# A change to a kernel

A Trainium2 kernel in raw Bass. Each change is traced through the code before it is run; then its result is given, and at the end why.

## The inputs

From the reference program:

~~~python
D_MODEL = 1024
BATCH = 1
SEQ = 256
DEPTH = 1
POOL_WIDTH = D_MODEL // 2
POOL_WINDOWS = (2, 4, 8, 16)
N_POOL_GROUPS = len(POOL_WINDOWS)
POOL_GROUP = POOL_WIDTH // N_POOL_GROUPS
N_HEADS = 8
HEAD_DIM = 64
ATTN_WIDTH = N_HEADS * HEAD_DIM
MOBA_BLOCK = 256
MOBA_TOPK = 3
Q_CHUNK = 32
D_FF = 4 * D_MODEL
N_BRANCHES = 2
IN_WIDTH = POOL_WIDTH + 3 * ATTN_WIDTH + N_BRANCHES * D_MODEL
EPS = 1e-6
NEG = -1e30
DEPTH_2 = 2
MIX_WIDTH = D_MODEL
CONV_WIDTH = MIX_WIDTH // 2
ATT_WIDTH = MIX_WIDTH - CONV_WIDTH
N_ATT_HEADS = ATT_WIDTH // HEAD_DIM
N_CONV_GROUPS = CONV_WIDTH // HEAD_DIM
CONV_K = 3
N_MEM = 256
N_XHEADS = 4
XHEAD_DIM = D_MODEL // N_XHEADS
D_FF_2 = 2816
Q_BLOCK = 128
IN_COLS = 3 * CONV_WIDTH + 3 * ATT_WIDTH + N_ATT_HEADS
SPLITS = [CONV_WIDTH, 2 * CONV_WIDTH, 3 * CONV_WIDTH,
          3 * CONV_WIDTH + ATT_WIDTH, 3 * CONV_WIDTH + 2 * ATT_WIDTH,
          3 * CONV_WIDTH + 3 * ATT_WIDTH]
_drawn_inputs = setup_inputs
def setup_inputs(seed=0):
    out = dict(first_inputs(seed))
    for name, value in second_inputs(seed + 1).items():
        if name != "x":
            out[name + "_2"] = value
    return out
def setup_inputs(seed=0):
    import zlib
    import numpy as np
    out = dict(_drawn_inputs(seed))
    spreads = {}
    factors = {'b_gate': 8.0,
     'pool_scale': 2.986,
     'norm_mix_post': 2.843,
     'norm_mlp_pre': 3.272,
     'norm_mlp_post': 3.352,
     'g_xattn_2': 7.108,
     'g_mem_2': 4.807}
    for name, (base, spread) in spreads.items():
        noise = np.random.default_rng([zlib.crc32(name.encode()), seed]).standard_normal(out[name].shape)
        drawn = base * np.exp(spread * noise) if base else spread * noise
        out[name] = __import__('jax').numpy.asarray(drawn.astype(out[name].dtype))
    for name, factor in factors.items():
        out[name] = (out[name] * factor).astype(out[name].dtype)
    return out
~~~

## The kernel

This version passes the check below. Parts that the changes do not touch are left out, as marked.

~~~python
from contextlib import ExitStack
import numpy as np
import concourse.bass as bass
from concourse import mybir
F32 = mybir.dt.float32
F32R = mybir.dt.float32r
ALU = mybir.AluOpType
ACT = mybir.ActivationFunctionType
AX = mybir.AxisListType
P = 128
D = 1024
S = 256
TOK = S // P
KT = D // P
# ... lines 15 to 17 left out
XH, XDH = 4, 256
POOL_WINDOWS = (2, 4, 8, 16)
LAYERS = 2
EPS = 1e-6
NEG = -1e30
# ... lines 23 to 29 stand in the diff
B1_IN, B1_BRANCH, B1_OUT = 16, 4, 8 // 2
B1_FB = 8
B1_MLP = 4 * B1_FB
B1_UNITS = B1_IN + B1_BRANCH + B1_OUT + B1_MLP
FB = 11
# ... lines 35 to 40 left out
C_MIXPRE, C_MLPPRE, C_PSCALE, C_B1 = 0, 8, 16, 20
L_FFN1, L_MIX, L_MEM, L_XAT, L_FFN2, L_CONV, L_ATT, L_WCONV, L_BF, L_COLS = 0, 8, 16, 24, 32, 40, 44, 48, 60, 68
B1_PE = ["pool_mean", "pool_mix", "S0", "PT0", "PV0", "S1", "PT1", "PV1", "S2", "PT2",
         "PV2", "S3", "PT3", "PV3", "To"]
B1_ACT = ["p", "ypT_hi", "v", "exp0", "exp1", "exp2", "exp3",
# ... lines 46 to 52 stand in the diff
         "oT_hi", "V1", "xqT0", "xexp0", "xexp1", "xexp2", "xexp3", "PX2", "PX3"]
L_DVE = ["inv_sq", "qT", "bcol", "kT", "f_lo", "f_hi", "f", "fabs", "logf", "cum", "cT", "pad", "soft0", "rinv0", "PT0", "zcs", "u", "O0", "soft1",
         "rinv1", "PT1", "O1", "soft2", "rinv2", "PT2", "cv0", "KT0", "O2", "soft3", "zbs", "cv1", "rinv3", "PT3",
         "cv2", "y", "ycT_lo", "O3", "KT1", "oT_lo", "ysum", "V0", "ssq", "resconv", "xqT1", "xqT2",
         "xm0", "xneg0", "xm1", "xneg1", "xr0", "xn0", "xm2", "xneg2", "xr1", "xn1", "PX0", "xm3", "xneg3", "xr2", "xn2", "PX1",
         "xr3", "xn3"]
class Steps:
    def __init__(self, sem, names):
        self.sem, self.names, self.at = sem, names, 0
        assert len(set(names)) == len(names), names
    def upto(self, name, layer=0):
        return layer * len(self.names) + self.names.index(name) + 1
# ... lines 65 to 70 left out
def program(nc, x, mem, stream, cols, consts, sel, poolmat, poolw, gate_bias, post_gain, final_gain, out):
    with ExitStack() as ctx:
        def sb(name, shape, dt=F32):
            return ctx.enter_context(nc.sbuf_tensor(name, shape, dt))
        def sem(name):
            return ctx.enter_context(nc.semaphore(name))
        def tiles2(ap):
            return ap.rearrange("p (k n) -> p k n", k=2)
        res = sb("res", [P, TOK, D])
# ... lines 80 to 85 left out
        ident = cst[:, 0:P]
        negdist = cst[:, P:P + TRI]
        mask = cst[:, P + TRI:P + 2 * TRI]
        upto = cst[:, P + 2 * TRI:P + 2 * TRI + S]
        sel_r = sb("sel_r", [P, HEADS, P], F32R)
        ones = sb("ones", [P, 2])
        consts2 = sb("consts2", [P, 4, 2])
        colsA = sb("colsA", [P, C_B1 + LAYERS * L_COLS])
        colsL = sb("colsL", [P, L_COLS])
        gfin = sb("gfin", [P, D])
        scratch = sb("scratch", [P, D])
        stat = sb("stat", [P, 6, 6])
# ... lines 98 to 100 left out
        part = sb("part", [P, 4])
# ... lines 102 to 110 left out
        Pb = sb("Pb", [P, 4, 512])
# ... lines 112 to 117 left out
        Vx = sb("Vx", [P, TOK, D])
# ... lines 119 to 128 left out
        gate_sum, gate_act, up_sum, hid = (tiles2(Pb[:, i, :]) for i in range(4))
# ... lines 130 to 140 left out
        pw = Pb[:, 0, :].rearrange("p (g n) -> p g n", g=4)
        alibi = [accT[:, :, :].rearrange("p c n -> p (c n)"), pmat]
        m_tok = Pb[:, :, :].rearrange("p a n -> p (a n)").rearrange("p (t n) -> p t n", t=TOK)
        gpost = qk_tok[:, :, :, :].rearrange("p a t n -> p (a t n)")
        relu = Pb[:, 0:2, :]
        up_whole, up_part = PTb[:, 0:2, :], PTb[:, 2:4, :]
        sq = Pb[:, 2:4, :].rearrange("p a (k n) -> p (a k) n", k=2)
        sel_in = Vx[:, 0, :].rearrange("p (h n) -> p h n", h=HEADS)
        out_tok = Vx
        ps = ctx.enter_context(nc.psum_tensor("ps", [P, 8, 512], F32))
# ... lines 151 to 153 left out
        ident_in, cst_in, cols_in, pool_in, gbias_in, mem_in, gpost_in, gfin_in, out_sem = (
            sem(n) for n in ("ident_in", "cst_in", "cols_in", "pool_in", "gbias_in", "mem_in", "gpost_in", "gfin_in", "out_sem"))
# ... lines 156 to 161 left out
        quarter_ready = sem("quarter_ready")
        res_ready = sem("res_ready")
        turn_T = sem("turn_T")
        turn_hi, turn_lo = sem("turn_hi"), sem("turn_lo")
# ... lines 166 to 172 stand in the diff
                             "hid_ready", "hid_hi", "hid_lo"))
        half_done, half_crossed, half_summed, relu_ready, sq_ready, sq_hi, sq_lo = (
            sem(n) for n in ("half_done", "half_crossed", "half_summed", "relu_ready", "sq_ready", "sq_hi", "sq_lo"))
        inv_T, inv_ready = sem("inv_T"), sem("inv_ready")
# ... lines 177 to 187 stand in the diff
            return l * NST + (ST_LAYER + i)
        def rs(tile, t):
            return stat[:, tile, 4 + t:5 + t]
        def res_of(l, i):
            return l * PER_LAYER_RES + (8 + 4 * i + 4)
# ... lines 193 to 218 left out
        def _(sp):
# ... lines 220 to 227 left out
            for half in range(2):
                cs = slice(half * 512, half * 512 + 512)
                sp.dma_start(res[:, :, cs], x[:, :, cs]).then_inc(x_in[half], 16)
# ... lines 231 to 256 left out
        def _(pe):
# ... lines 258 to 262 left out
            def wide(r3, c, part, banks, tiles=None, first=False):
# ... lines 264 to 267 left out
                if first:
                    for wait, x_, w, start, stop in ((lambda k: pe.wait_ge(*((first_hi, k + 1) if k < 3 else (unit_hi, 1))),
# ... lines 270 to 273 left out
                        for k in range(4):
                            wait(k)
                            for t in range(TOK):
                                last = mm(ps[:, banks[t], :], x_[:, k, t * P:(t + 1) * P], w[:, k, :], start and k == 0, stop)
                    last.then_inc(unit_used, 1)
                    return
                for k in range(4):
                    kk = 4 * part + k
                    if tiles is not None and kk % 2 == 0:
                        pe.wait_ge(turn_lo, tiles + kk // 2 + 1)
                    for t in range(TOK):
                        hi, lo = xT_hi[:, kk, t * P:(t + 1) * P], xT_lo[:, kk, t * P:(t + 1) * P]
                        mm(ps[:, banks[t], :], hi, wh[:, k, :], kk == 0, False)
                        mm(ps[:, banks[t], :], hi, wl[:, k, :], False, False)
                        last = mm(ps[:, banks[t], :], lo, wh[:, k, :], False, kk == 7)
# ... lines 289 to 324 left out
            def flipped(r3, c, part, banks, tiles=None, half_sem=None):
# ... lines 326 to 330 left out
                def out(f):
                    return ps[:, banks[f // 2], (f % 2) * S:(f % 2) * S + S]
                def hi_passes(k, f):
                    kk = 4 * part + k
                    mm(out(f), wh[:, k, tile(f)], xT_hi[:, kk, :], kk == 0 and f % 2 == 0, False)
                    return mm(out(f), wl[:, k, tile(f)], xT_hi[:, kk, :], False, kk == KT - 1 and f % 2 == 1)
                def one(k, f):
                    kk = 4 * part + k
# ... lines 339 to 343 left out
                if part == 0:
# ... lines 345 to 366 left out
            def merged(r3, c, part, b, tiles=None, half_sem=None, between=None):
# ... lines 368 to 372 left out
                def some(ks, fs):
                    for k in ks:
                        kk = 4 * part + k
# ... lines 376 to 378 left out
                    for k in ks:
                        kk = 4 * part + k
# ... lines 381 to 383 left out
                if part == 0:
# ... lines 385 to 406 left out
            def inv_turn(stat_i, tile=T_FFN, bank=4):
                pe.wait_ge(rstd, rstd_done(stat_i))
                for t in range(TOK):
                    last = nc.tensor.transpose(ps[:, bank, t * P:(t + 1) * P],
                                               rs(tile, t).to_broadcast([P, P]), ident)
                last.then_inc(inv_T, 1)
            def turn(src, banks, wait=None):
                for k in range(KT):
                    if wait is not None:
                        wait(k)
                    for t in range(TOK):
                        last = nc.tensor.transpose(ps[:, banks[k // 2], (k % 2) * S + t * P:(k % 2) * S + (t + 1) * P],
                                                   src[:, t, k * P:(k + 1) * P], ident)
                    if k % 2 == 1:
                        last.then_inc(turn_T, 1)
            def turn_half(src, banks, k0):
                for k in range(4):
                    for t in range(TOK):
# ... lines 425 to 430 stand in the diff
                        rows = slice(e * DH, e * DH + DH)
                        last = mm(ps[:, 4 + e, o0:o0 + nk], qT[rows, hp, t * P:(t + 1) * P], kT[rows, hp, 0:nk],
                                  t == 0, not forget and t == 1)
                if forget:
                    for e in range(2):
# ... lines 436 to 438 left out
            def prob_turn(hp):
                for e in range(2):
                    for b in range(3):
                        last = nc.tensor.transpose(ps[:, 4 + e, b * P:(b + 1) * P],
                                                   Pb[:, 2 * (hp % 2) + e, b * P:(b + 1) * P], ident)
# ... lines 444 to 453 left out
            A, B, N, U = (0, 1), (2, 3), (4, 5, 6, 7), (0, 1, 2, 3)
            BB = lambda n: b_dve.upto(n)
            pe.wait_ge(set_ready, 2)
            warm(WARM_X)
            pe.wait_ge(ident_in, 16)
            turn(res, N, wait=lambda k: pe.wait_ge(x_in[k // 4], 16))
            warm(WARM_FIRST)
            wide(0, 0, 0, A, tiles=0, first=True)
            wide(0, 1, 1, A, tiles=0)
            inv_turn(ST_X)
            flipped(0, 2, 0, B)
            pe.wait_ge(b_act.sem, b_act.upto("p"))
# ... lines 466 to 475 left out
            pe.wait_ge(b_dve.sem, BB("yT"))
# ... lines 477 to 480 left out
            pe.wait_ge(b_dve.sem, BB("qT"))
            wide(0, 6, 0, B)
            wide(0, 7, 1, B)
            for i in range(8):
                hp = i // 2
                if i == 2:
                    pe.wait_ge(b_act.sem, b_act.upto("v"))
                if i == 0:
                    pe.wait_ge(b_dve.sem, BB("kT"))
                if i in (4, 6):
                    pe.wait_ge(b_dve.sem, BB(f"gate{hp - 2}"))
                wide(0, 8 + i, i % 2, (A, B)[hp % 2])
                if i % 2 == 0:
                    if hp:
                        pe.wait_ge(b_dve.sem, BB(f"PT{hp - 1}"))
                        values(hp - 1).then_inc(b_pe.sem, b_pe.one(f"PV{hp - 1}"))
                    scores(hp, False).then_inc(b_pe.sem, b_pe.one(f"S{hp}"))
                else:
                    pe.wait_ge(b_act.sem, b_act.upto(f"exp{hp}"))
                    prob_turn(hp).then_inc(b_pe.sem, b_pe.one(f"PT{hp}"))
            pe.wait_ge(b_dve.sem, BB("gate3"))
            def values3():
                pe.wait_ge(b_dve.sem, BB("PT3"))
                values(3).then_inc(b_pe.sem, b_pe.one("PV3"))
            tall(0, 16, 0, 0, True, False, sT_hi, sT_lo, between=values3)
            pe.wait_ge(b_dve.sem, BB("O3"))
            turn_half(o_tok, (6, 7), 0).then_inc(b_pe.sem, b_pe.one("To"))
            tall(0, 17, 2, 0, False, True, sT_hi, sT_lo)
            pe.wait_ge(b_dve.sem, BB("oT_lo"))
            tall(0, 18, 4, 4, True, False, sT_hi, sT_lo)
            tall(0, 19, 6, 4, False, True, sT_hi, sT_lo)
            turn(m_tok, (0, 1, 2, 3), wait=lambda k: pe.wait_ge(b_dve.sem, BB("mh0" if k < 4 else "mh1")))
# ... lines 513 to 519 stand in the diff
                    merged(r3, c + 1, 1, 4, tiles, half_done, norm_rows)
                    return
                if j == 1:
                    pe.wait_ge(inv_ready, 3)
                else:
# ... lines 525 to 532 left out
            def norm_rows():
                inv_turn(ST_NORM1, bank=0)
                inv_turn(ST_MEM, T_MEM, 1)
# ... lines 536 to 544 left out
            warm(WARM_NORM)
            pe.wait_ge(set_ready, 3)
            with pe.Fori(0, LAYERS) as l:
                def ffn(which, base):
                    L3 = l * (LAYER // 3)
# ... lines 550 to 556 stand in the diff
                            merged(r3, c, 0, 4, tiles)
                            merged(r3, c + 1, 1, 4, tiles, gate_done,
                                   lambda: inv_turn(in_layer(l, (ST_FFN1, ST_FFN2)[which]), bank=0))
                            return
                        if j == 1 and isinstance(jr, int):
# ... lines 562 to 578 left out
                    down(L3, base + FFN - 1, 0, FB - 1, stop=True, k0=2)
                def wait_act(n):
                    pe.wait_ge(l_act.sem, l_act.upto(n, l))
                def wait_dve(n):
                    pe.wait_ge(l_dve.sem, l_dve.upto(n, l))
# ... lines 584 to 590 stand in the diff
                inv_turn(in_layer(l, ST_MIX), T_MIX, 6)
                flipped(L3, m0 + 2, 0, B)
                flipped(L3, m0 + 3, 1, B)
                pe.wait_ge(unit_lo, upto_unit(L3, m0 + 4))
                for k in range(KT):
# ... lines 596 to 627 left out
                turn(mem_tok, (6, 7, 2, 3), wait=mem_wait)
# ... lines 629 to 655 left out
                wait_dve("ycT_lo")
                wait_dve("oT_lo")
                tall(L3, m0 + 21, 0, 4, True, False, sT_hi, sT_lo)
                tall(L3, m0 + 22, 2, 4, False, True, sT_hi, sT_lo)
                wait_dve("ssq")
# ... lines 661 to 667 stand in the diff
                flipped(L3, m0 + 27, 0, B)
                l_pe.one("XQ2")
                flipped(L3, m0 + 28, 1, B, half_sem=l_pe.sem)
                def x_scores(h):
# ... lines 672 to 680 left out
                def x_turn(h):
                    wait_dve(f"xn{h}")
                    for m in range(2):
                        for t in range(TOK):
                            last = nc.tensor.transpose(ps[:, 4 + h, m * S + t * P:m * S + (t + 1) * P],
                                                       Pb[:, h, t * S + m * P:t * S + (m + 1) * P], ident)
                    last.then_inc(l_pe.sem, l_pe.one(f"PX{h}"))
                def x_values(h):
# ... lines 689 to 696 left out
                    last.then_inc(turn_T, 1)
# ... lines 698 to 716 left out
        def _(act):
            copy, square, exp = ACT.Copy, ACT.Square, ACT.Exp
# ... lines 719 to 723 left out
            def turn_round(before, banks, gain):
                for b in range(BT):
                    act.wait_ge(turn_T, before + b + 1)
                    if gain is None:
                        last = nc.scalar.activation(xT_hi[:, 2 * b:2 * b + 2, :], tiles_of(banks[b]), copy)
                    else:
                        for k in (2 * b, 2 * b + 1):
                            last = nc.scalar.activation(xT_hi[:, k, :], tiles_of(banks[b])[:, k % 2, :], copy,
                                                        scale=gain[:, k:k + 1])
                    last.then_inc(turn_hi, 1)
            def squares(src, tile, before):
                for t in range(TOK):
                    if t or not isinstance(before, int) or before:
                        act.wait_ge(sums, before + t)
                    ap = src(t)
                    out_ = scratch[:, 0:ap.free_size()]
                    if len(ap.shape) == 3:
                        out_ = out_.rearrange("p (a n) -> p a n", a=ap.shape[1])
                    nc.scalar.activation(out_, ap, square, accum_out=stat[:, tile, t:t + 1]).then_inc(sums, 1)
            def product_squares(i, last_unit, before):
                for q in range(4):
                    if q < 3:
                        act.wait_ge(quarter_ready, 3 * i + q + 1)
# ... lines 747 to 753 stand in the diff
                    h = 2 * hp + e
                    for t, (o0, nk) in enumerate(((0, P), (P, S))):
                        pr = Pb[:, 2 * (hp % 2) + e, o0:o0 + nk]
                        last = nc.scalar.activation(pr, pr, exp, scale=-1.0, bias=soft[:, 0, 8 * t + h:8 * t + h + 1],
                                                    accum_out=soft[:, 1, 8 * t + h:8 * t + h + 1])
                return last
            A, B, N, U = (0, 1), (2, 3), (4, 5, 6, 7), (0, 1, 2, 3)
            res_t = lambda t: res[:, t, :]
            def used(r3, c):
                act.wait_ge(unit_used, upto_unit(r3, c))
            def projected(banks, dst, tile):
                for t in range(TOK):
                    last = nc.scalar.activation(dst(t), ps[:, banks[t], :], copy, scale=rs(tile, t))
# ... lines 767 to 769 left out
            def wait_pe1(n):
                act.wait_ge(b_pe.sem, b_pe.upto(n))
            def wait_dve1(n):
                act.wait_ge(b_dve.sem, b_dve.upto(n))
            def did1(ins, n):
                ins.then_inc(b_act.sem, b_act.one(n))
            act.wait_ge(set_ready, 1)
            nc.scalar.activation(scratch[:, 0:2], ones[:], copy).then_inc(table_ready, 1)
            act.wait_ge(cols_in, 16)
            turn_round(0, N, colsA[:, C_MIXPRE:C_MIXPRE + KT])
# ... lines 780 to 785 left out
            squares(res_t, T_FFN, 0)
# ... lines 787 to 789 left out
            act.wait_ge(rstd, rstd_done(ST_X))
            did1(projected(A, lambda t: p_tok[:, t, :], T_FFN), "p")
# ... lines 792 to 799 left out
            for g in range(4):
                last = nc.scalar.activation(sT_hi[:, g, :], ps[:, 4 + g // 2, (g % 2) * S:(g % 2) * S + S], copy,
                                            scale=colsA[:, C_PSCALE + g:C_PSCALE + g + 1])
            did1(last, "ypT_hi")
# ... lines 804 to 807 left out
            did1(projected(B, lambda t: v_tok[:, t, :], T_FFN), "v")
            round_unit(0, 10)
            for hp in range(PAIRS):
                round_unit(0, 11 + 2 * hp)
                wait_dve1(f"soft{hp}")
                did1(probs(hp), f"exp{hp}")
                round_unit(0, 12 + 2 * hp)
            for i in range(4):
                wait_dve1(f"gate{i}")
                did1(nc.scalar.activation(gates[i], gates[i], ACT.Sigmoid), f"sig{i}")
            wait_pe1("To")
            did1(nc.scalar.activation(sT_hi[:, 4:8, :], ps[:, 6:8, :].rearrange("p b (k n) -> p (b k) n", k=2), copy), "oT_hi")
            act.dma_start(gpost, post_gain).then_inc(gpost_in, 16)
# ... lines 821 to 829 left out
            turn_round(2 * BT, U, colsA[:, C_MLPPRE:C_MLPPRE + KT])
            c0 = B1_UNITS - B1_MLP
            round_unit(0, c0 + 2)
            squares(res_t, T_FFN, 8)
# ... lines 834 to 873 left out
            with act.Fori(0, LAYERS) as l:
                L3 = l * (LAYER // 3)
                def wait_pe(n):
                    act.wait_ge(l_pe.sem, l_pe.upto(n, l))
                def wait_dve(n):
                    act.wait_ge(l_dve.sem, l_dve.upto(n, l))
                def did(ins, n):
                    ins.then_inc(l_act.sem, l_act.one(n))
                def ffn(which, base):
# ... lines 883 to 887 left out
                    turn_round(turns_before(l, 0 if which == 0 else 5), U, g)
                    round_unit(L3, base + 2)
                    squares(res_t, T_FFN, sums_of(l, (0, 4)[which]) - 2)
# ... lines 891 to 928 left out
                        round_unit(L3 + j, base + 7)
                    round_unit(L3, base + FFN - 1)
                    gate_crossing(0, FB - 1)
                    gate(0, FB - 1)
                    up_crossing(L3, base + FFN - 4, 0, FB - 1)
# ... lines 934 to 940 stand in the diff
                def unit(i):
                    round_unit(L3, m0 + i)
                turn_round(turns_before(l, 1), N, colsL[:, L_MIX:L_MIX + KT])
                unit(2)
                squares(res_t, T_MIX, sums_of(l, 1) - 2)
# ... lines 946 to 953 left out
                did(nc.scalar.activation(f_exp[0:HEADS], f_abs[0:HEADS], exp, scale=-1.0), "fexp")
                act.wait_ge(l_act.sem, l_act.upto("fexp", l))
# ... lines 956 to 958 left out
                did(projected(A, lambda t: v_tok[:, t, :], T_MIX), "v")
# ... lines 960 to 985 left out
                for c in range(4):
                    last = nc.scalar.activation(sT_hi[:, c, :], accT[:, c, :], copy, scale=colsL[:, L_CONV + c:L_CONV + c + 1])
                did(last, "yc_hi")
                did(nc.scalar.activation(ysq, accT[:, :, :], square), "ysq")
                unit(19)
                wait_pe("To")
                for c in range(4):
                    last = nc.scalar.activation(sT_hi[:, 4 + c, :], ps[:, 4 + c // 2, (c % 2) * S:(c % 2) * S + S], copy,
                                                scale=colsL[:, L_ATT + c:L_ATT + c + 1])
# ... lines 995 to 1003 left out
                turn_round(turns_before(l, 3), N, colsL[:, L_XAT:L_XAT + KT])
# ... lines 1005 to 1008 left out
                did(nc.scalar.activation(xqT[:, 0:4, :], two_banks(0), copy, scale=XDH ** -0.5), "xqT0")
                unit(29)
                unit(30)
                act.wait_ge(rstd, rstd_done(in_layer(l, ST_XAT)))
                for h in range(XH):
                    wait_dve(f"xneg{h}")
                    for t in range(TOK):
                        last = nc.scalar.activation(Pb[:, h, t * S:(t + 1) * S], ps[:, h, t * S:(t + 1) * S], exp,
                                                    scale=rs(T_XAT, t), bias=xmax[:, 1, 2 * h + t:2 * h + t + 1],
# ... lines 1018 to 1027 left out
            for t in range(TOK):
                act.wait_ge(res_ready, res_of(LAYERS, -1) - 1 + t)
                act.wait_ge(sums, sums_of(LAYERS, 0) - 2 + t)
                nc.scalar.activation(scratch[:], res[:, t, :], square, accum_out=stat[:, T_XAT, t:t + 1]).then_inc(sums, 1)
            act.wait_ge(fin_gain, 1)
            act.wait_ge(rstd, rstd_done(ST_LAYER + LAYERS * NST))
            nc.scalar.activation(out_tok[:, 0, :], out_tok[:, 0, :], copy, scale=rs(T_XAT, 0)).then_inc(fin_ready[0], 1)
        @block.vector
        def _(dve):
            sub, mul, add, mx = ALU.subtract, ALU.mult, ALU.add, ALU.max
# ... lines 1038 to 1042 left out
            def rest(dst, src, hi, gain=None):
                if gain is None:
                    return nc.vector.tensor_tensor(dst, src, hi.bitcast(F32), sub)
                return stt(out=dst, in0=src, scalar=gain, in1=hi.bitcast(F32), op0=mul, op1=sub)
            def turn_rest(before, banks, gain):
                for b in range(BT):
                    dve.wait_ge(turn_hi, before + b + 1)
                    if gain is None:
                        last = rest(xT_lo[:, 2 * b:2 * b + 2, :], tiles_of(banks[b]), xT_hi[:, 2 * b:2 * b + 2, :])
                    else:
                        for k in (2 * b, 2 * b + 1):
                            last = rest(xT_lo[:, k, :], tiles_of(banks[b])[:, k % 2, :], xT_hi[:, k, :], gain[:, k:k + 1])
# ... lines 1055 to 1057 left out
            def projected(banks, dst, tile):
                for t in range(TOK):
                    last = nc.vector.tensor_scalar(dst(t), ps[:, banks[t], :], rs(tile, t), None, mul)
                return last
            def maxima(hp, bias):
                for e in range(2):
                    h = 2 * hp + e
                    for t, (o0, nk) in enumerate(((0, P), (P, S))):
                        last = nc.vector.tensor_tensor_reduce(
                            out=Pb[:, 2 * (hp % 2) + e, o0:o0 + nk], in0=ps[:, 4 + e, o0:o0 + nk],
                            in1=bias(e)[:, o0:o0 + nk], scale=-1.0, scalar=BIG, op0=add, op1=ALU.min,
# ... lines 1069 to 1077 left out
            def values_out(hp):
                for t in range(TOK):
                    o = o_tok[:, t, hp * P:(hp + 1) * P].rearrange("p (e d) -> p e d", e=2)
                    r = rinv[:, 8 * t + 2 * hp:8 * t + 2 * hp + 2].unsqueeze(2).to_broadcast([P, 2, DH])
                    last = nc.vector.tensor_tensor(o, ps[:, 4 + t, TRI:512].rearrange("p (e d) -> p e d", e=2), r, mul)
                return last
            A, B, N, U = (0, 1), (2, 3), (4, 5, 6, 7), (0, 1, 2, 3)
            def wait_pe1(n):
                dve.wait_ge(b_pe.sem, b_pe.upto(n))
            def wait_act1(n):
                dve.wait_ge(b_act.sem, b_act.upto(n))
            def wait_own1(n):
                dve.wait_ge(b_dve.sem, b_dve.upto(n))
            def did1(ins, n):
                ins.then_inc(b_dve.sem, b_dve.one(n))
# ... lines 1093 to 1099 left out
            turn_rest(0, N, colsA[:, C_MIXPRE:C_MIXPRE + KT])
# ... lines 1101 to 1114 left out
            did1(nc.vector.tensor_copy(yT, two_banks(6)), "yT")
            used(0, 3)
            did1(stt(out=qT, in0=two_banks(2), scalar=DH ** -0.5, in1=over(inv_row, 4), op0=mul, op1=mul), "qT")
# ... lines 1118 to 1121 left out
            did1(last, "ypT_lo")
            rest_unit(0, 7)
            used(0, 5)
            did1(nc.vector.tensor_tensor(kT, two_banks(0), over(inv_row, 4), mul), "kT")
# ... lines 1126 to 1129 left out
            for hp in range(PAIRS):
                wait_pe1(f"S{hp}")
                if hp:
                    did1(values_out(hp - 1), f"O{hp - 1}")
                dve.wait_ge(alibi_ready, hp + 1)
                did1(maxima(hp, lambda e: alibi[hp % 2][:, e * TRI:(e + 1) * TRI]), f"soft{hp}")
                rest_unit(0, 11 + 2 * hp)
                used(0, 9 + 2 * hp)
                if hp == 0:
                    dve.wait_ge(sums, 4)
                for t in range(TOK):
                    last = stt(out=gates[hp][:, t, :], in0=ps[:, (A, B)[hp % 2][t], :], scalar=rs(T_FFN, t),
                               in1=gbias[:, hp * 512:(hp + 1) * 512], op0=mul, op1=add)
                did1(last, f"gate{hp}")
                wait_act1(f"exp{hp}")
                did1(inverse_sums(hp), f"rinv{hp}")
                wait_pe1(f"PT{hp}")
                did1(probs_T(hp), f"PT{hp}")
# ... lines 1148 to 1150 left out
            did1(values_out(3), "O3")
            wait_act1("oT_hi")
            did1(rest(sT_lo[:, 4:8, :], two_banks(6), sT_hi[:, 4:8, :]), "oT_lo")
# ... lines 1154 to 1156 left out
            for half in range(2):
                for t in range(TOK):
                    last = nc.vector.tensor_tensor(m_tok[:, t, half * 512:half * 512 + 512], gates[half][:, t, :],
                                                   ps[:, 2 * half + t, :], mul)
            did1(last, "m1")
            rest_unit(0, 20)
            wait_own1("m1")
            for q in range(4):
                half, t = divmod(q, TOK)
# ... lines 1166 to 1169 left out
                did1(nc.vector.tensor_tensor(PTb[:, q, :], gates[2 + half][:, t, :], ps[:, 4 + q, :], mul), f"m2q{q}")
                wait_own1(f"m2q{q}")
                mq = m_tok[:, t, half * 512:half * 512 + 512]
                last = nc.vector.tensor_tensor(mq, mq, PTb[:, q, :], add)
                if t == 1:
                    did1(last, f"mh{half}")
# ... lines 1176 to 1195 stand in the diff
            rest_unit(0, c0 + 2)
            rest_unit(0, c0 + 3)
            def half_in(jr, j, half, b=0):
                dve.wait_ge(half_crossed, 2 * (jr + j) + half + 1)
                nc.vector.tensor_tensor(tiles2(up_whole[:, half, :]), main_of(b + 2 * half), tiles2(up_part[:, half, :]),
                                        add).then_inc(half_summed, 1)
            def squared(jr, j):
                if j or not isinstance(jr, int):
                    dve.wait_ge(sq_lo, jr + j)
                for half in range(2):
                    dve.wait_ge(half_summed, 2 * (jr + j) + half + 1)
                    stt(out=tiles2(relu[:, half, :]), in0=tiles2(up_whole[:, half, :]), scalar=0.0, in1=inv_both, op0=mx,
                        op1=mul).then_inc(relu_ready, 1)
                dve.wait_ge(relu_ready, 2 * (jr + j + 1))
                r = relu.rearrange("p a (k n) -> p (a k) n", k=2)
                nc.vector.tensor_tensor(sq, r, r, mul).then_inc(sq_ready, 1)
# ... lines 1212 to 1230 left out
            with dve.Fori(0, 2) as r:
                for b in range(3):
# ... lines 1233 to 1237 left out
                    rest_unit(r * 4, c + 4)
                    if b != 1:
                        sq_rest(r * 3, b + 2, SQ_TILE[b])
                    rest_unit(r * 4, c + 5)
# ... lines 1242 to 1248 stand in the diff
                def wait_pe(n):
                    dve.wait_ge(l_pe.sem, l_pe.upto(n, l))
                def wait_act(n):
                    dve.wait_ge(l_act.sem, l_act.upto(n, l))
                def wait_own(n):
                    dve.wait_ge(l_dve.sem, l_dve.upto(n, l))
                def did(ins, n):
                    ins.then_inc(l_dve.sem, l_dve.one(n))
                def onto_res(i, last_unit, base, scale):
                    for q in range(4):
                        half, t = divmod(q, TOK)
# ... lines 1260 to 1263 left out
                        r = res[:, t, half * 512:half * 512 + 512]
                        stt(out=r, in0=ps[:, base + q, :], scalar=scale(t), in1=r, op0=mul, op1=add).then_inc(res_ready, 1)
                def ffn(which, base):
                    fb = l * (2 * FB)
                    f0 = which * FB
                    turn_rest(turns_before(l, 0 if which == 0 else 5), U, colsL[:, (L_FFN1, L_FFN2)[which]:][:, 0:KT])
                    rest_unit(L3, base + 1)
                    rest_unit(L3, base + 2)
                    def gate_in(jr, j, inv=None, b=0):
                        n = fb + jr + (f0 + j + 1)
                        dve.wait_ge(gate_crossed, n)
                        nc.vector.tensor_tensor(gate_sum, main_of(b), gate_cross, add).then_inc(gate_summed, 1)
                        if inv is not None:
                            inv_copy(inv, bank=0)
                        dve.wait_ge(gate_summed, n)
                        nc.vector.tensor_tensor(gate_scaled, gate_sum, inv_both, mul).then_inc(gate_by_rms, 1)
                    def hidden(jr, j, b=0):
                        n = fb + jr + (f0 + j + 1)
                        dve.wait_ge(up_crossed, n)
                        nc.vector.tensor_tensor(up_sum, main_of(b + 2), up_cross, add).then_inc(up_summed, 1)
# ... lines 1284 to 1287 left out
                        stt(out=hid, in0=up_sum, scalar=0.5, in1=gate_act, op0=mul, op1=mul).then_inc(hid_ready, 1)
# ... lines 1289 to 1314 left out
                    onto_res((0, 4)[which], (L3, base + FFN - 1), 4, lambda t: rs(T_FFN, t))
# ... lines 1316 to 1320 left out
                turn_rest(turns_before(l, 1), N, colsL[:, L_MIX:L_MIX + KT])
# ... lines 1322 to 1325 left out
                did(nc.vector.tensor_tensor(inv_sq[:], inv_row[:], inv_row[:], mul), "inv_sq")
                used(L3, m0 + 1)
                did(stt(out=qT, in0=two_banks(0), scalar=DH ** -0.5, in1=over(inv_row, 4), op0=mul, op1=mul), "qT")
# ... lines 1329 to 1332 left out
                did(nc.vector.tensor_tensor_reduce(out=bpick[:], in0=ident[:, 0:HEADS], in1=colsL[:, L_BF:L_BF + HEADS],
                                                   scale=1.0, scalar=0.0, op0=mul, op1=add, accum_out=bcol[:]), "bcol")
                unit(5)
                used(L3, m0 + 3)
                did(nc.vector.tensor_tensor(kT, two_banks(2), over(inv_row, 4), mul), "kT")
# ... lines 1338 to 1340 left out
                did(nc.vector.tensor_tensor(f_lo[hi], ps[lo, 4, 0:S], inv_row[lo, :], mul), "f_lo")
                did(nc.vector.tensor_tensor(f_hi[hi], ps[hi, 4, 0:S], inv_row[hi, :], mul), "f_hi")
                wait_own("f_hi")
                did(stt(out=f_all[hi], in0=f_hi[hi], scalar=bcol[hi], in1=f_lo[hi], op0=add, op1=add), "f")
                wait_own("f")
                did(stt(out=f_abs[hi], in0=f_all[hi], scalar=-1.0, in1=f_all[hi], op0=mul, op1=mx), "fabs")
# ... lines 1347 to 1350 left out
                did(nc.vector.tensor_tensor_scan(f_cum[hi], ones[hi, 0:1].to_broadcast([HEADS, S]), f_neg[hi], 0.0, mul, add),
# ... lines 1352 to 1370 left out
                did(nc.vector.tensor_tensor(zcT, zcT, over(inv_sq, 4), mul), "zcs")
                used(L3, m0 + 10)
                wait_own("zcs")
                did(nc.vector.tensor_tensor(uT[:, :, 2:2 + S], two_banks(0), zcT, mul), "u")
# ... lines 1375 to 1390 left out
                def conv(tap):
                    for c in range(4):
                        w = colsL[:, L_WCONV + 4 * tap + c:L_WCONV + 4 * tap + c + 1]
                        src = uT[:, c, tap:tap + S]
                        if tap == 0:
                            last = nc.vector.tensor_scalar(accT[:, c, :], src, w, None, mul)
                        else:
                            last = stt(out=accT[:, c, :], in0=src, scalar=w, in1=accT[:, c, :], op0=mul, op1=add)
# ... lines 1399 to 1407 left out
                did(nc.vector.tensor_tensor(kTx[:, 0:4, :], two_banks(0), over(inv_mem, 4), mul), "KT0")
# ... lines 1409 to 1414 left out
                did(nc.vector.tensor_tensor(zbT, zbT, over(inv_row, 4), mul), "zbs")
# ... lines 1416 to 1424 left out
                did(nc.vector.tensor_tensor(accT[:, :, :], accT[:, :, :], zbT, mul), "y")
# ... lines 1426 to 1435 left out
                did(nc.vector.tensor_tensor(kTx[:, 4:8, :], two_banks(2), over(inv_mem, 4), mul), "KT1")
# ... lines 1437 to 1443 left out
                did(nc.vector.tensor_reduce(ysum, ysq.rearrange("p c n -> p n c"), AX.X, add), "ysum")
# ... lines 1445 to 1450 left out
                did(nc.vector.tensor_copy(stat[:, T_CONV, 0:2], ps[:, 0, 0:4:2]), "ssq")
                unit(23)
                unit(24)
                dve.wait_ge(rstd, rstd_done(in_layer(l, ST_CONV)))
                used(L3, m0 + 22)
                for half in range(2):
                    for t in range(TOK):
                        r = res[:, t, half * 512:half * 512 + 512]
                        last = stt(out=r, in0=ps[:, 4 + 2 * half + t, :], scalar=rs(T_CONV, t), in1=r, op0=mul, op1=add)
# ... lines 1460 to 1462 left out
                onto_res(2, (L3, m0 + 24), 0, lambda t: rs(T_ATT, t))
                turn_rest(turns_before(l, 3), N, colsL[:, L_XAT:L_XAT + KT])
# ... lines 1465 to 1467 left out
                did(nc.vector.tensor_scalar(xqT[:, 4:6, :], tiles_of(2), XDH ** -0.5, None, mul), "xqT1")
                used(L3, m0 + 28)
                did(nc.vector.tensor_scalar(xqT[:, 6:8, :], tiles_of(3), XDH ** -0.5, None, mul), "xqT2")
                dve.wait_ge(rstd, rstd_done(in_layer(l, ST_XAT)))
                def x_shift(h):
# ... lines 1473 to 1476 left out
                    did(stt(out=xmax[:, 1, 2 * h:2 * h + 2], in0=xmax[:, 0, 2 * h:2 * h + 2], scalar=-1.0,
                            in1=stat[:, T_XAT, 4:6], op0=mul, op1=mul), f"xneg{h}")
                def x_norm(h):
# ... lines 1480 to 1482 left out
                    for t in range(TOK):
                        pr = Pb[:, h, t * S:(t + 1) * S]
                        last = nc.vector.tensor_scalar(pr, pr, rinv[:, 8 * t + h:8 * t + h + 1], None, mul)
# ... lines 1486 to 1506 left out
            for t in range(TOK):
                dve.wait_ge(res_ready, res_of(LAYERS, -1) - 1 + t)
                nc.vector.tensor_tensor(out_tok[:, t, :], res[:, t, :], gfin[:], mul).then_inc(fin_gain, 1)
            dve.wait_ge(fin_gain, 2)
            dve.wait_ge(rstd, rstd_done(ST_LAYER + LAYERS * NST))
            nc.vector.tensor_scalar(out_tok[:, 1, :], out_tok[:, 1, :], rs(T_XAT, 1), None, mul).then_inc(fin_ready[1], 1)
        @block.gpsimd
        def _(pool):
# ... lines 1515 to 1517 left out
            for i, value in enumerate((1.0 / D, 2.0 / D, EPS, -0.5)):
                nc.gpsimd.memset(consts2[:, i, :], value).then_inc(set_ready, 1)
            pool.wait_ge(set_ready, 7)
            def statistic(i, tile, width):
                total, mean, inv = (stat[:, tile, 2 * i_:2 * i_ + 2] for i_ in range(3))
                nc.gpsimd.tensor_tensor(mean, total, consts2[:, 0 if width == D else 1, :], ALU.mult).then_inc(rstd, 1)
                pool.wait_ge(rstd, rstd_done(i) - 2)
                nc.gpsimd.tensor_tensor(mean, mean, consts2[:, 2, :], ALU.add).then_inc(rstd, 1)
                pool.wait_ge(rstd, rstd_done(i) - 1)
                nc.gpsimd.tensor_tensor(inv, mean, consts2[:, 3, :], ALU.pow).then_inc(rstd, 1)
            pool.wait_ge(sums, 2)
            statistic(ST_X, T_FFN, D)
            pool.wait_ge(sums, 4)
            statistic(ST_MEM, T_MEM, D)
            pool.wait_ge(cst_in, 16)
            for hp in range(PAIRS):
                if hp == 1:
                    pool.wait_ge(b_pe.sem, b_pe.upto("pool_mean"))
                if hp >= 2:
                    pool.wait_ge(b_dve.sem, b_dve.upto(f"soft{hp - 2}"))
                for e in range(2):
# ... lines 1539 to 1550 stand in the diff
                nc.gpsimd.tensor_copy(colsL[:], colsA[:, bass.ds(l * L_COLS + C_B1, L_COLS)]).then_inc(cols_ready, 1)
                for i, (tile, n_sum, width) in enumerate((
                        (T_FFN, 0, D), (T_MIX, 1, D), (T_ATT, 2, 512), (T_CONV, None, 512), (T_XAT, 3, D), (T_FFN, 4, D))):
                    if n_sum is None:
                        pool.wait_ge(l_dve.sem, l_dve.upto("ssq", l))
                    else:
                        pool.wait_ge(sums, sums_of(l, n_sum))
                    statistic(in_layer(l, i), tile, width)
            pool.wait_ge(sums, sums_of(LAYERS, 0))
            statistic(ST_LAYER + LAYERS * NST, T_XAT, D)
def _wide(w):
    return w.reshape(2, 4, P, 512).transpose(0, 2, 1, 3).reshape(2, P, UNIT)
def _tall(w):
    n = w.shape[0] // (2 * P)
    return w.reshape(n, 2, P, D).transpose(0, 2, 1, 3).reshape(n, P, UNIT)
# ... lines 1566 to 1601 left out
def _constants():
# ... lines 1603 to 1608 left out
    upto = ok.T[0:P, :].astype(np.float32)
    cst = np.concatenate([np.eye(P, dtype=np.float32), tri(dist), tri(mask), upto], 1)
# ... lines 1611 to 1620 left out
def kernel(**a):
# ... lines 1622 to 1631 left out
    arrays = {
        "x": a["x"].reshape(TOK, P, D).transpose(1, 0, 2),
        "mem": a["mem_2"].reshape(TOK, P, D).transpose(1, 0, 2),
# ... lines 1635 to 1647 left out
    out = nc.dram_tensor("out", (TOK, P, D), F32, kind="ExternalOutput").ap()
    program(nc, *aps, out)
    r = run_bass_kernel_spmd(nc, [arrays], core_ids=[0])
    return r.results[0]["out"].reshape(1, S, D)
~~~

## The check

Each version is built for the chip and then run in the instruction-level simulator with its race detector on. The run must end, and the outputs must be finite and agree with the reference within bounds. A version can fail by a data race, a semaphore race, a deadlock, NaN or inf, wrong values, a read of memory that it has not written, or a refusal by the build. The simulator fills memory that was never written with NaN and refuses most reads of bytes that still belong to an earlier tile.

## Change 1, to the kernel above

~~~diff
--- before.py
+++ after.py
@@ -23,7 +23,7 @@
 BIG = 3e38
 F_COLS = KT * 2 * HEADS
 F_STEP, F_LOW = 64, 32
-WARM_X, WARM_FIRST, WARM_NORM = 3, 3, 7
+WARM_X, WARM_FIRST, WARM_NORM = 3, 3, 5
 UNIT = 2048
 RING = 3
 TRI = 3 * P
@@ -46,7 +46,7 @@
           "sig0", "sig1", "sig2", "sig3", "oT_hi"]
 B1_DVE = ["yT", "qT", "ypT_lo", "kT", "soft0", "gate0", "rinv0", "PT0", "O0", "soft1", "gate1", "rinv1", "PT1",
           "O1", "soft2", "gate2", "rinv2", "PT2", "O2", "soft3", "gate3", "rinv3", "PT3", "O3", "oT_lo",
-          "m1", "m2q0", "m2q1", "mh0", "m2q2", "m2q3", "mh1", "postmix", "postmlp"]
+          "m1", "m2q0", "m2q1", "mh0", "m2q2", "m2q3", "mh1", "postmixa", "postmixb", "postmlpa", "postmlpb"]
 L_PE = ["S0", "PT0", "PV0", "S1", "PT1", "PV1", "S2", "PT2", "PV2", "S3", "PT3", "PV3", "To", "ssq",
         "XQ2", "SX0", "SX1", "SX2", "PX0", "SX3", "PX1", "PX2", "PX3"]
 L_ACT = ["fexp", "fln", "v", "cT_hi", "zc", "exp0", "exp1", "zb", "exp2", "exp3", "yc_hi", "ysq",
@@ -166,7 +166,7 @@
         sums = sem("sums")
         rstd = sem("rstd")
         sel_ready = sem("sel_ready")
-        part_sum = sem("part_sum")
+        post_rstd = sem("post_rstd")
         cols_ready = sem("cols_ready")
         gate_done, gate_crossed, gate_summed, gate_by_rms, gate_silu, up_crossed, up_summed, hid_ready, hid_hi, hid_lo = (
             sem(n) for n in ("gate_done", "gate_crossed", "gate_summed", "gate_by_rms", "gate_silu", "up_crossed", "up_summed",
@@ -177,11 +177,13 @@
         alibi_ready = sem("alibi_ready")
         b_pe, b_act, b_dve = Steps(sem("b_pe"), B1_PE), Steps(sem("b_act"), B1_ACT), Steps(sem("b_dve"), B1_DVE)
         l_pe, l_act, l_dve = Steps(sem("l_pe"), L_PE), Steps(sem("l_act"), L_ACT), Steps(sem("l_dve"), L_DVE)
-        ST_X, ST_MEM, ST_WOUT, ST_NORM1, ST_MLP, ST_LAYER = range(6)
+        ST_X, ST_MEM, ST_NORM1, ST_LAYER = range(4)
         ST_FFN1, ST_MIX, ST_ATT, ST_CONV, ST_XAT, ST_FFN2, NST = range(7)
         T_FFN, T_MEM, T_MIX, T_CONV, T_ATT, T_XAT = range(6)
         SQ_TILE = (0, 0, 4)
         PER_LAYER_RES, PER_LAYER_TURN, PER_LAYER_QUARTERS, PER_LAYER_SUMS = 16, 6 * BT, 15, 10
+        def post_done(n, t):
+            return 5 * n + 2 * t + 3
         def rstd_done(i):
             return 3 * i + 3
         def in_layer(l, i):
@@ -425,6 +427,15 @@
                         last = nc.tensor.transpose(ps[:, banks[k // 2], (k % 2) * S + t * P:(k % 2) * S + (t + 1) * P],
                                                    src[:, t, (k0 + k) * P:(k0 + k + 1) * P], ident)
                 return last
+            def turn_res(banks, before):
+                for half in range(2):
+                    for t in range(TOK):
+                        pe.wait_ge(res_ready, before + 2 * half + t + 1)
+                        for k in range(4 * half, 4 * half + 4):
+                            last = nc.tensor.transpose(ps[:, banks[k // 2], (k % 2) * S + t * P:(k % 2) * S + (t + 1) * P],
+                                                       res[:, t, k * P:(k + 1) * P], ident)
+                            if t == 1 and k % 2 == 1:
+                                last.then_inc(turn_T, 1)
             def scores(hp, forget):
                 for t, (o0, nk) in enumerate(((0, P), (P, S))):
                     for e in range(2):
@@ -513,7 +524,7 @@
             for i in range(4):
                 tall(0, 20 + i, 2 * i, 4, i == 0, i == 3, xT_hi, xT_lo, tiles=BT)
             warm(WARM_NORM)
-            turn(res, U, wait=lambda k: pe.wait_ge(res_ready, 2 if k < 4 else 4))
+            turn_res(U, 0)
             def up(r3, c, jr, j, tiles=None):
                 if tiles is not None:
                     merged(r3, c, 0, 4, tiles)
@@ -550,7 +561,7 @@
                     fb = l * (2 * FB)
                     f0 = which * FB
                     before = res_of(l, -1 if which == 0 else 2)
-                    turn(res, U, wait=lambda k: pe.wait_ge(res_ready, before - 2 if k < 4 else before))
+                    turn_res(U, before - 4)
                     tl = turns_before(l, 0 if which == 0 else 5)
                     def gate_up(r3, c, jr, j, tiles=None):
                         if tiles is not None:
@@ -584,7 +595,7 @@
                 ffn(0, B1_UNITS)
                 L3 = l * (LAYER // 3)
                 m0 = B1_UNITS + FFN
-                turn(res, N, wait=lambda k: pe.wait_ge(res_ready, res_of(l, 0) - (2 if k < 4 else 0)))
+                turn_res(N, res_of(l, 0) - 4)
                 tl = turns_before(l, 1)
                 flipped(L3, m0, 0, A, tiles=tl)
                 flipped(L3, m0 + 1, 1, A, tiles=tl)
@@ -661,7 +672,7 @@
                 wait_act("V1")
                 tall(L3, m0 + 23, 4, 0, True, False, sT_hi, sT_lo)
                 tall(L3, m0 + 24, 6, 0, False, True, sT_hi, sT_lo)
-                turn(res, N, wait=lambda k: pe.wait_ge(res_ready, res_of(l, 1) - (2 if k < 4 else 0)))
+                turn_res(N, res_of(l, 1) - 4)
                 tl = turns_before(l, 3)
                 flipped(L3, m0 + 25, 0, A, tiles=tl)
                 flipped(L3, m0 + 26, 1, A, tiles=tl)
@@ -747,7 +758,7 @@
                     else:
                         act.wait_ge(unit_used, upto_unit(*last_unit))
                     act.wait_ge(sums, before + q)
-                    nc.scalar.activation(scratch[:, 0:512], ps[:, 4 + q, :], square,
+                    nc.scalar.activation(scratch[:, 0:512], ps[:, 4 + q, :], square, scale=D ** -0.5,
                                          accum_out=part[:, q:q + 1]).then_inc(sums, 1)
             def probs(hp):
                 for e in range(2):
@@ -934,7 +945,7 @@
                     hid_round(0, FB - 1, k0=2)
                     round_unit(L3, base + FFN)
                     round_unit(L3, base + FFN + 1)
-                act.wait_ge(b_dve.sem, b_dve.upto("postmlp"))
+                act.wait_ge(b_dve.sem, b_dve.upto("postmlpb"))
                 act.dma_start(mem_tok, mem).then_inc(mem_in, 16)
                 ffn(0, B1_UNITS)
                 m0 = B1_UNITS + FFN
@@ -1176,20 +1187,29 @@
             turn_rest(BT, (0, 1, 2, 3), None)
             for c in range(21, 25):
                 rest_unit(0, c)
-            def post_norm(stat_i, gain, name, before):
-                dve.wait_ge(gpost_in, 16)
-                for q in range(4):
-                    half, t = divmod(q, TOK)
+            def post_norm(n, gain, name, before):
+                def scaled(q):
+                    half = q // TOK
                     dve.wait_ge(sums, before + q + 1)
-                    last = nc.vector.tensor_tensor(Pb[:, q, :], ps[:, 4 + q, :], gain[:, half * 512:half * 512 + 512], mul)
-                did1(last, name)
-                dve.wait_ge(rstd, rstd_done(stat_i))
-                wait_own1(name)
-                for q in range(4):
+                    return nc.vector.tensor_tensor(Pb[:, q, :], ps[:, 4 + q, :], gain[:, half * 512:half * 512 + 512], mul)
+                def onto(q):
                     half, t = divmod(q, TOK)
                     r = res[:, t, half * 512:half * 512 + 512]
                     stt(out=r, in0=Pb[:, q, :], scalar=rs(T_MIX, t), in1=r, op0=mul, op1=add).then_inc(res_ready, 1)
-            post_norm(ST_WOUT, gpost[:, 0:D], "postmix", 4)
+                dve.wait_ge(gpost_in, 16)
+                scaled(0)
+                scaled(1)
+                did1(scaled(2), f"{name}a")
+                dve.wait_ge(post_rstd, post_done(n, 0))
+                wait_own1(f"{name}a")
+                onto(0)
+                did1(scaled(3), f"{name}b")
+                dve.wait_ge(post_rstd, post_done(n, 1))
+                onto(1)
+                onto(2)
+                wait_own1(f"{name}b")
+                onto(3)
+            post_norm(0, gpost[:, 0:D], "postmix", 4)
             turn_rest(2 * BT, U, colsA[:, C_MLPPRE:C_MLPPRE + KT])
             c0 = B1_UNITS - B1_MLP
             rest_unit(0, c0 + 1)
@@ -1242,7 +1262,7 @@
                     if b == 1:
                         sq_rest(r * 3, b + 2, SQ_TILE[b])
                     rest_unit(r * 4, c + 6)
-            post_norm(ST_MLP, gpost[:, D:2 * D], "postmlp", 10)
+            post_norm(1, gpost[:, D:2 * D], "postmlp", 10)
             b_dve.closed()
             with dve.Fori(0, LAYERS) as l:
                 L3 = l * (LAYER // 3)
@@ -1539,12 +1559,21 @@
                     slope = 2.0 ** (-8.0 * (2 * hp + e + 1) / HEADS)
                     last = nc.gpsimd.tensor_scalar(alibi[hp % 2][:, e * TRI:(e + 1) * TRI], negdist, slope, None, ALU.mult)
                 last.then_inc(alibi_ready, 1)
-            for i, n_sums, tile in ((ST_WOUT, 8, T_MIX), (ST_NORM1, 10, T_FFN), (ST_MLP, 14, T_MIX)):
-                pool.wait_ge(sums, n_sums)
-                if i != ST_NORM1:
-                    nc.gpsimd.tensor_tensor(stat[:, T_MIX, 0:2], part[:, 0:2], part[:, 2:4], ALU.add).then_inc(part_sum, 1)
-                    pool.wait_ge(part_sum, 1 if i == ST_WOUT else 2)
-                statistic(i, tile, D)
+            def post_statistic(n, before):
+                both, done = stat[:, T_MIX, 0:2], 5 * n
+                pool.wait_ge(sums, before + 2)
+                nc.gpsimd.tensor_tensor(both, part[:, 0:2], consts2[:, 2, :], ALU.add).then_inc(post_rstd, 1)
+                pool.wait_ge(post_rstd, done + 1)
+                for t in range(TOK):
+                    mean, inv = stat[:, T_MIX, 2 + t:3 + t], rs(T_MIX, t)
+                    pool.wait_ge(sums, before + 3 + t)
+                    nc.gpsimd.tensor_tensor(mean, stat[:, T_MIX, t:t + 1], part[:, 2 + t:3 + t], ALU.add).then_inc(post_rstd, 1)
+                    pool.wait_ge(post_rstd, done + 2 * t + 2)
+                    nc.gpsimd.tensor_tensor(inv, mean, consts2[:, 3, 0:1], ALU.pow).then_inc(post_rstd, 1)
+            post_statistic(0, 4)
+            pool.wait_ge(sums, 10)
+            statistic(ST_NORM1, T_FFN, D)
+            post_statistic(1, 10)
             pool.wait_ge(cols_in, 16)
             with pool.Fori(0, LAYERS) as l:
                 pool.wait_ge(turn_lo, turns_before(l, 0))
~~~

### Trace

1. The hunks, in order:
   - `WARM_NORM` goes from 7 to 5.
   - `B1_DVE`: `postmix`/`postmlp` become a/b pairs.
   - Semaphore `part_sum` is replaced by `post_rstd`.
   - The `ST_*` list shrinks to four, and `post_done` is added.
   - A new PE helper `turn_res` replaces four `turn(res, ...)` calls: banks U with `before` 0, banks U in `ffn`, banks N after `ffn(0)`, and banks N before the cross attention.
   - The ACT square gets `scale=D ** -0.5`.
   - The ACT wait moves to `postmlpb`.
   - DVE `post_norm` is reordered, touching Pb, banks 4-7 and res.
   - Pool gets `post_statistic`, which touches `part` and `stat[:, T_MIX]`.

2. Names and counts. `ST_X, ST_MEM, ST_NORM1, ST_LAYER` are 0 to 3, and Pool issues those statistics in that order, so `rstd_done(ST_NORM1)` = 9 follows 6. The layers start at index 3 with `NST` = 6, and the Pool loop runs six statistics per layer. No printed line still names `ST_WOUT`, `ST_MLP` or `part_sum`. The warm-up count orders no data. This part holds.

3. Does `post_rstd` reach each waited value for the right reason? For n = 0 the `both` add gives 1. For t = 0, add gives 2 and pow gives 3. For t = 1, add gives 4 and pow gives 5. `post_done(0, 0)` = 3 and `post_done(0, 1)` = 5. For n = 1 the values are 6 to 10, with waits at 8 and 10. Only Pool increments this semaphore, and its own waits at 1, 2 and 4 separate each write from the read after it.

4. Is the statistic itself right? `part` q is half q // 2, tile q % 2. `both` = part[0:2] + EPS (`consts2[:, 2, :]`), after sums before + 2, which is 6 for the first use. Then `part[:, 2 + t]` is added at sums 7 and 8, where ACT has finished q = 2 and q = 3. Squaring with scale D^-0.5 gives x²/D, so the total is mean + EPS, and the pow uses `consts2[:, 3, 0:1]` = -0.5. All operands are fp32 in SBUF, which Pool may read. The sums total 14 after the second use, as `sums_of` needs.

5. `post_norm` on DVE. `scaled(0..2)` write Pb 0 to 2, and the third signals `a`. Per the Trainium skill's VectorE page, the drain does not make a same-engine read-after-write safe, so a wait is required. `wait_own1(f"{name}a")` covers slots 0 to 2, since the PSUM page states that the VectorE queue is strict FIFO. `wait_own1(f"{name}b")` covers slot 3. `onto(0)` and `onto(2)` use tile 0 after `post_done(n, 0)`; `onto(1)` and `onto(3)` come after `post_done(n, 1)`. Could DVE block Pool by waiting before `scaled(3)`? Value 3 needs sums before + 3, which ACT reaches at q = 2 without DVE. There is no cycle. Each bank 4 + q is read by DVE only after ACT's `sums` for that q.

6. Reuse of `part` and T_MIX in the second post-norm: ACT writes `part` again only after the MLP, which follows the turn that waited on res_ready 4, which follows DVE's use of all five `post_rstd` values. That closes it.

7. `turn_res` counts. `res_ready` rises in q order: (half 0, t 0), (0, 1), (1, 0), (1, 1). The helper waits before + 1, + 2, + 3, + 4 in that order, so every `res` block read has been written. `res_of(0, -1) - 4` = 4 and `res_of(0, 0) - 4` = 8. `turn_T` fires at t = 1 with k = 1, 3, 5, 7: four increments, each after both tiles of that bank. Readers of the turned data see complete banks.

8. The same waits used to guard the destination banks as well. What does each call overwrite, and when? In `turn_res(U, 0)`, banks 0-3 receive data while the product stands in 4-7 (`ps[:, 4 + q, :]`). They are disjoint, so nothing was lost. At the layer-entry U call, the previous product is also in 4-7: `post_norm` reads 4 + q, and the closing `ffn` uses base 4. Disjoint again.

9. The call after `ffn(0)` is `turn_res(N, res_of(l, 0) - 4)`, with N = (4, 5, 6, 7). The preceding DVE step is `onto_res((0, 4)[which], (L3, base + FFN - 1), 4, ...)`, which reads `ps[:, base + q, :]`, so q reads bank 4 + q. Layer 0 by hand:
   - DVE q = 0 reads bank 4 and raises `res_ready` to 9. DVE q = 1 then reads bank 5 and raises it to 10.
   - PE at half 0, t 0 waits for 8 + 0 + 0 + 1 = 9. It then loops k = 0 to 3 and writes `ps[:, banks[k // 2], ...]`. k = 0, 1 go to bank 4, which is free. k = 2, 3 go to bank 5, columns 0:128 and 256:384.
   - Bank 5 is released only by value 10, which PE awaits at t = 1, after those two writes.

10. Does anything else hold PE back from bank 5? PE's only wait inside that loop is the one for 9. DVE's q = 1 comes after q = 0, and its read of 512 columns can run while PE transposes k = 0 to 3. The old line waited `res_of(l, 0) - 2` = 10 for every k < 4, so q = 0 and q = 1 were both finished. Half 1 repeats the pattern: after 11, PE writes banks 6 and 7 while q = 3 may still have bank 7 to read; 12 comes too late. Besides the possible overlap, the Trainium skill's PSUM page says that a TensorE write and a VectorE read in one bank and quadrant at once raise a collision.

11. The call before the cross attention uses N after `onto_res(2, ..., 0, ...)`, which reads banks 0-3. Banks 4-7 were read by the earlier `resconv` step on the same queue, so the early start is harmless there. For `ffn(1)`, the producer's base lies in lines left out, so nothing is claimed.

12. Weighing: the post-norm pipeline, its counts and its arithmetic hold. The certain fault is the transposes for k = 2, 3 into bank 5 (and k = 6, 7 into bank 7) that nothing orders after DVE's read of that bank, in both layers. Wrong values could follow from it, but the unordered access itself is met first. The forecast is a data race in PSUM.

Verdict before the run: it fails with a data race (chance of passing: 4 in 100).

### Result

The version failed with a data race.

~~~text
PsumBankConflict: PSUM bank conflict (core 0): PE WRITE(ps) and the earlier DVE READ(ps) both use PSUM bank 5, partitions 0-31, and nothing orders them: the earlier instruction is DVE instruction #322 and engine PE is only synchronized with DVE instructions through #321.
Prior Instruction I-6044 : DVE TensorScalarPtr wait:S[quarter_ready]>=R[DVE_tmp_6041] out=[dt.float32@res_set+1024:[[2048, 128], [1, 512]]] in=[dt.float32@ps_set+2560:[[4096, 128], [1, 512]], dt.float32@stat_set+5:[[36, 128], [1, 1]], dt.float32@res_set+1024:[[2048, 128], [1, 512]]] op0=AluOpType.mult reverse0=False op1=AluOpType.add reverse1=False apply_transpose=False is_tensor_scalar_addr=False is_scalar_tensor_tensor=True is_tensor_tensor_scan=False negate_second_output=False  update:S[res_ready]++1
Current Instruction I-2187 :  PE Matmult out=[dt.float32@ps_set+2560:[[4096, 128], [1, 128]]] in=[dt.float32@cst_set:[[1152, 128], [1, 128]], dt.float32@res_set+256:[[2048, 128], [1, 128]]] start_tensor_calc=True stop_tensor_calc=True is_transpose=True tile_size=(128, 128) tile_position=(0, 0) 
~~~

## Trying a fix

Steps 9 and 10 found this fault: DVE #322 is `onto_res` q = 1 reading bank 5, and PE's transpose (k = 2, t = 0) is synchronized only through #321, q = 0. A repair can release each bank in `turn_res` by its own count, `before + k // 2 + 1`; this also covers bank 7.

~~~diff
--- before.py
+++ after.py
@@ -431,6 +431,7 @@
                 for half in range(2):
                     for t in range(TOK):
-                        pe.wait_ge(res_ready, before + 2 * half + t + 1)
                         for k in range(4 * half, 4 * half + 4):
+                            if t == 0 and k % 2 == 0:
+                                pe.wait_ge(res_ready, before + k // 2 + 1)
                             last = nc.tensor.transpose(ps[:, banks[k // 2], (k % 2) * S + t * P:(k % 2) * S + (t + 1) * P],
                                                        res[:, t, k * P:(k + 1) * P], ident)
~~~

Waits of 1 to 4 above `before` now precede the first write of each bank, so bank 5 follows q = 1 and bank 7 follows q = 3. The t = 1 blocks come after the same counts, and `turn_T` still rises four times. The remaining risk is a later fault hidden by this one, such as the `ffn(1)` producer in left-out lines; a base of 0 or 4 there is covered. Chance of passing: 90 in 100.

The patched version passed the check.

The pass agrees with the forecast; the patched version was not run on a chip. The patch cures the fault: each bank's first write now waits for the count that follows its read. Where the product stands elsewhere it orders more than needed: at k = 2, 3, 6 and 7, tile 0 now waits for tile 1's count. Tile 0 keeps the early start for two of each half's four column blocks, k = 0, 1, 4 and 5. The base before `ffn(1)` was left open, not guessed.

## Why change 1 failed

The rule is the one step 10 takes from the PSUM page of the Trainium skill: a TensorE write and a VectorE access in one bank and quadrant must be ordered, or they can raise `PSUM_COLLISION`, so on a chip the run could end with that error and wrong data (not run). Before the change, the old `turn` wait also released the banks: two at a time, after both their reads.

The trace in hindsight. The forecast was right, for the right cause; steps 9 and 10 decided it. The second pair, bank 7 at q = 3, was not reported, since the run stopped first; in the patched version k = 6 waits for 12, which covers it. The patched version keeps the new `post_norm` and `post_statistic`, which settles those for the simulator. Step 11 left the producer before `ffn(1)` open, on left-out lines; that call passes too, under the patched waits. Before the cross attention, banks 4 and 6 keep the early start and pass with it. For banks 5 and 7 the patch delays tile 0, so no run tests step 11's claim there; it rests on the printed order of the DVE reads.

To carry over. When a wait is split into finer steps because source tiles arrive one by one, check which destination PSUM banks the old wait also released, and count the semaphore value that frees each bank against the order of the new writes.
